# A change to a kernel

A Trainium2 kernel in Tile. Each change is traced through the code before it is run; then its result is given, and at the end why.

## The inputs

From the reference program:

~~~python
D_MODEL = 1024
BATCH = 1
SEQ = 256
DEPTH = 2
GRID_W = 64
CTX_LEN = 256
HEAD_DIM = 64
MIX_HEADS = D_MODEL // HEAD_DIM
A_Q_HEADS = MIX_HEADS // 2
A_KV_HEADS = A_Q_HEADS // 4
B_Q_HEADS = MIX_HEADS - A_Q_HEADS
B_KV_HEADS = B_Q_HEADS // 4
WINDOW = 128
BLOCK = 128
NA_ROWS = 8
NA_COLS = 16
NA_QCOLS = 16
NA_KCOLS = NA_QCOLS + NA_COLS
C_HEADS = D_MODEL // (2 * HEAD_DIM)
C_V_DIM = 2 * HEAD_DIM
D_FF = 4 * D_MODEL
ROPE_THETA = 10000.0
EPS = 1e-6
A_QW = A_Q_HEADS * HEAD_DIM
A_KVW = A_KV_HEADS * HEAD_DIM
B_QW = B_Q_HEADS * HEAD_DIM
B_KVW = B_KV_HEADS * HEAD_DIM
EVEN_WIDTHS = (A_QW, A_KVW, A_KVW, B_QW, B_KVW, B_KVW)
EVEN_IN = A_QW + 2 * A_KVW + B_QW + 2 * B_KVW
EVEN_OUT = A_QW + B_QW
C_QKW = C_HEADS * 2 * HEAD_DIM
C_VW = C_HEADS * C_V_DIM
ODD_IN = 2 * C_QKW + C_VW
A_HEADS = 6
A_NOPE = 64
A_ROPE = 32
A_V = 64
Q_LORA = 768
KV_LORA = 256
B_HEADS = 6
DILATED_PATTERNS = ((128, 1), (512, 4), (2048, 16))
C_HEADS_2 = 4
IDX_HEADS = 8
IDX_DIM = 64
def setup_inputs(seed=0):
    out = dict(first_inputs(seed))
    for name, value in second_inputs(seed + 1).items():
        if name != "x":
            out[name + "_2"] = value
    return out
def setup_inputs(seed=0):
    import zlib
    import numpy as np
    out = dict(_drawn_inputs(seed))
    spreads = {}
    factors = {'norm1_g': 5.11,
     'a_sink': 8.0,
     'b_rpb': 8.0,
     'lam_q1': 8.0,
     'lam_k1': 3.142,
     'lam_q2': 3.138,
     'subln_g': 6.192,
     'b_ada_2': 5.642,
     'q_norm_g_2': 8.0,
     'kv_norm_g_2': 8.0}
    for name, (base, spread) in spreads.items():
        noise = np.random.default_rng([zlib.crc32(name.encode()), seed]).standard_normal(out[name].shape)
        drawn = base * np.exp(spread * noise) if base else spread * noise
        out[name] = jnp.asarray(drawn.astype(out[name].dtype))
    for name, factor in factors.items():
        out[name] = (out[name] * factor).astype(out[name].dtype)
    return out
~~~

## The kernel

This version passes the check below. Parts that the changes do not touch are left out, as marked.

~~~python
import contextlib
import math
import numpy as np
import concourse.bass as bass
import concourse.tile as tile
from concourse import mybir
F32 = mybir.dt.float32
F32R = mybir.dt.float32r
I32 = mybir.dt.int32
AF = mybir.ActivationFunctionType
OP = mybir.AluOpType
AX = mybir.AxisListType
PSUM = bass.MemoryType.PSUM
# ... lines 14 to 19 left out
PACK = {}
# ... lines 21 to 63 left out
    for q0, c0, n in ((0, 0, 128), (128, 128, 256)):
# ... lines 65 to 77 left out
    def add(key, w, r0, nk, c0, nc_):
        plan.append((key, [(w[r0:r0 + 128 * nk, c0:c0 + nc_], 0, nc_)], nk, nc_))
    def group(key, w, c0, n=256):
# ... lines 81 to 96 left out
        for c0 in (0, 256):
            add("l0in", w, r0, 4, c0, 256)
    for c0 in (512, 768, 1024, 1280):
# ... lines 100 to 137 left out
        for hh in range(2):
# ... lines 139 to 149 left out
class Weights:
# ... lines 151 to 153 left out
        self.raws, self.ahead, self.bufs = raws, ahead, bufs
# ... lines 155 to 189 left out
    def get(self, key):
        i = self.i
        assert self.plan[i][0].startswith(key), (self.plan[i][0], key)
        end = len(self.plan)
        while self.i_split < min(end, i + 1 + self.ahead):
            while self.i_dma < min(end, self.i_split + self.raws):
                self._dma()
            self._split()
        self.i += 1
        return self.parts.pop(i)
def cols(c, n=128):
    return slice(n * c, n * c + n)
class Weave:
    def __init__(self):
        self.t, self.streams = 0.0, []
        self.done, self.free = {}, {}
    def spent(self, dur, key=None):
        self.t += dur
        if key is not None:
            self.done[key] = self.t
    def after(self, *keys):
        if any(k not in self.done for k, _ in keys):
            return None
        return max([0.0] + [self.done[k] + d for k, d in keys])
    def add(self, gen, first=False):
        s = [gen, next(gen, None)]
        if s[1] is not None:
            self.streams.insert(0, s) if first else self.streams.append(s)
# ... lines 218 to 235 left out
class Net:
    def __init__(self, nc, tc, A, out, pools):
        self.nc, self.tc, self.A, self.out = nc, tc, A, out
        self.sb, self.ps = pools
# ... lines 240 to 242 left out
    def k4(self, shape, dt=F32, name="k4"):
        return self.sb.tile(shape, dt, name=name, tag="K4", bufs=24)
# ... lines 245 to 251 left out
    def const(self, shape, dt=F32, name="c"):
        return self.sb.tile(shape, dt, name=name, tag=name, bufs=1)
# ... lines 254 to 262 left out
    def e(self, shape=(128, 512), dt=F32):
        return self.sb.tile(list(shape), dt, name="e", tag="e", bufs=6)
    def sm(self, shape, dt=F32):
        return self.sb.tile(list(shape), dt, name="sm", tag="sm", bufs=48)
    def psum(self, tag, shape=(128, 512)):
        bufs = {"mm": 4, "s": 2, "pt": 1, "om": 1}[tag]
        return self.ps.tile(list(shape), F32, name=tag, tag=tag, bufs=bufs)
    def mm3(self, ps, w, x, start, stop, skip=False):
        mm = self.nc.tensor.matmul
        mm(ps, w[0], x[0], start=start, stop=False, skip_group_check=skip)
        mm(ps, w[0], x[1], start=False, stop=False, skip_group_check=skip)
        mm(ps, w[1], x[0], start=False, stop=stop, skip_group_check=skip)
    def rsqrt(self, ss, n, scale, eps, pool=False):
# ... lines 276 to 281 left out
        V = self.nc.vector
# ... lines 283 to 287 left out
        for _ in range(3):
# ... lines 289 to 303 left out
    def after(self, dst, dep):
        self.nc.gpsimd.tensor_copy(dst[0:1, 0:1], dep[0:1, 0:1])
    def split(self, hi, lo, t, sh=None, lo_eng=None):
        nc = self.nc
        hf = hi.bitcast(F32)
        if sh is None:
            nc.scalar.copy(hi, t)
            return (lo_eng or nc.vector).tensor_tensor(lo, t, hf, op=OP.subtract)
        self.hi_op = nc.scalar.activation(hi, t, AF.Identity, bias=sh)
        return nc.vector.scalar_tensor_tensor(lo, t, sh, hf, op0=OP.add, op1=OP.subtract)
    def setup(self):
        nc, A = self.nc, self.A
        V = nc.vector
        self.ident = self.small(128)
# ... lines 318 to 333 left out
        def turn(t, name):
            p = self.psum("om")
            nc.tensor.transpose(p[:, :128], t, self.ident)
            t = self.small(128)
            V.tensor_copy(t, p[:, :128])
            return t
        v0 = rows(("c", "c_ctx", "c_2"))
        self.xin = []
        for nm in ("x", "ctx"):
# ... lines 343 to 352 left out
        th = self.sm([128, 24])
        nc.scalar.activation(th, vc[:, :24], AF.Tanh, scale=0.5)
        V.scalar_tensor_tensor(th, th, 1.0, vc[:, :24], op0=OP.add, op1=OP.mult)
        self.sc = self.small(24)
        V.tensor_scalar(self.sc, th, 0.5, None, op0=OP.mult)
# ... lines 358 to 375 left out
    def consts1(self, i, dep):
        names = (("perm", "cos", "sin"), ("maska", "maskb"), ("causal", "cos2", "sin2"))[i]
        c0, n = PACK[names[0]][0], sum(PACK[x][1] for x in names)
# ... lines 379 to 387 left out
        nc, A, V = self.nc, self.A, self.nc.vector
# ... lines 389 to 394 left out
    def lam(self):
        nc, A, V = self.nc, self.A, self.nc.vector
        lv = self.e([1, 256])
        for i, nm in enumerate(("lam_q1", "lam_k1", "lam_q2", "lam_k2")):
            nc.scalar.dma_start(lv[:, 64 * i:64 * i + 64], A[nm])
        s = self.sm([1, 2])
        pr = self.e([1, 64])
# ... lines 402 to 416 left out
    def ada_pe(self, w, g, dst, bias, bufs=4, ps="mm", dep=None):
# ... lines 418 to 431 left out
        pt = self.psum("om", [128, 2, 128])
# ... lines 433 to 435 left out
        for i, (dst, v, bias) in enumerate(items):
# ... lines 437 to 439 left out
        nc, V = self.nc, self.nc.vector
# ... lines 441 to 463 left out
    def start(self, first):
        nc, V, A = self.nc, self.nc.vector, self.A
# ... lines 466 to 468 left out
        def load(what):
            for o in what.split():
# ... lines 471 to 475 left out
                for part in range(2):
                    c0 = 1024 * part + 256 * q
# ... lines 478 to 484 left out
        ss = self.sm([128, 4])
# ... lines 486 to 493 left out
        def turn(r, k):
            pt = self.psum("s", [128, 2, 128])
            for t in range(2):
                nc.tensor.transpose(pt[:, t], self.xin[2 * r + t][:, cols(k)], self.ident)
            (nc.scalar.copy if k % 2 and r else V.tensor_copy)((self.hx, self.hc)[r][k], pt.rearrange("p a b -> p (a b)"))
# ... lines 499 to 644 left out
    def norm(self, l, which, r, h, a, ss=None):
        if ss is None:
            ss = self.sq_stats(h)
# ... lines 648 to 666 left out
    def wide_parts(self, key, a, k0, k1):
        mm = self.nc.tensor.matmul
# ... lines 669 to 714 left out
        nc, V = self.nc, self.nc.vector
# ... lines 716 to 739 left out
    def even_kv(self, wv, ab, pss):
        nc, V = self.nc, self.nc.vector
        kk = [self.k4([128, 2, 512], F32R, name="kp") for _ in range(2)]
        v = self.sb.tile([128, 4, 128], F32, name="v", tag="v", bufs=2)
        self.kk[ab], self.v[ab] = kk, v
        ts = []
        for ps in pss:
            t = self.e()
            nc.scalar.copy(t, ps)
            ts.append(t)
        t0 = wv.t
        def keys():
            t = ts[0]
            if ab == 0:
                yield lambda: max(t0 + 2, wv.free.get("om", 0))
                self.rope(t[:, 0:256])
                wv.spent(0.43)
                wv.free["om"] = wv.t + 1.4
            for kvh in range(2):
                own, oth = cols(kvh, 64), cols(1 - kvh, 64)
                d = kk[kvh]
                nc.scalar.copy(d[own, 0], t[own])
                V.tensor_tensor(d[own, 1], t[own], d[own, 0].bitcast(F32), op=OP.subtract)
                nc.scalar.copy(d[oth, 0], t[own])
                V.tensor_copy(d[oth, 1], d[own, 1].bitcast(F32))
            wv.done["k", ab] = wv.t
            yield lambda: max(t0 + 2 + 0.5, wv.free.get("pt", 0))
            pt = self.psum("pt", [128, 4, 128])
            for tt in range(4):
                nc.tensor.transpose(pt[:, tt], ts[1][:, cols(tt)], self.ident)
            V.tensor_copy(v, pt)
            wv.spent(0.43, ("v", ab))
            wv.free["pt"] = wv.t + 1.6
        wv.add(keys(), True)
    def even_wide(self, wv, a, use):
        pss = [self.psum("mm") for _ in range(2)]
        for kh in range(2):
            wh, wl = self.W.get("l0in")
            for k in range(4):
# ... lines 779 to 782 left out
                wv.spent(1.28)
                yield lambda: 0
        use(pss)
    def even_products(self, wv, a, dep):
# ... lines 787 to 791 left out
        def vectors(g):
# ... lines 793 to 795 left out
            wv.spent(4.0)
# ... lines 797 to 801 left out
        for op in "q0 q1 a2 kv a3 o0 a4 o1 a5 o2 o3".split():
# ... lines 803 to 810 left out
    def even_out(self, wv, g):
        wh, wl = self.W.get("l0out")
        ys = self.ys
        yield lambda: wv.after((("y", 3, 1), 1.5))
        for m in range(2):
            ps = self.psum("mm")
            for k in range(4):
                self.mm3(ps, (wh[:, k, cols(m)], wl[:, k, cols(m)]), (ys[k][:, 0], ys[k][:, 1]), k == 0, k == 3)
                wv.spent(0.64)
                yield lambda: 0
            for r, h in enumerate((self.hx, self.hc)):
# ... lines 822 to 833 left out
    def even_scores(self, ab, j, ctx, qt, us, q, kk):
        nc, V = self.nc, self.nc.vector
        kvh = j // 2
        nm = self.sm([128, 2])
        sm = self.sm([128, 2])
        es = []
        sink = self.nsink[:, 2 * j:2 * j + 2]
        if ctx:
# ... lines 842 to 846 left out
            V.tensor_reduce(nm, s2, axis=AX.X, op=OP.max, negate=True)
            if ab == 0:
                V.tensor_tensor(nm, nm, sink, op=OP.min)
        for hh in range(2):
            c = slice(hh, hh + 1)
            if ctx:
                e = self.e([128, 256])
                nc.scalar.activation(e, s2[:, hh], AF.Exp, bias=nm[:, c], accum_out=sm[:, c])
                es.append(e)
# ... lines 856 to 860 left out
            if qt == 0:
                b, ev, sv = (us[hh][:, 128:640] if ab else self.K["maska"][:, 256:768]), e, s
            else:
                b = us[hh] if ab else self.masks
# ... lines 865 to 867 left out
            V.tensor_tensor_reduce(ev, sv, b, -1.0, sink[:, c] if ab == 0 else 3.0e38,
                                   op0=OP.add, op1=OP.min, accum_out=nm[:, c])
            nc.scalar.activation(e, e, AF.Exp, bias=nm[:, c], scale=-1.0, accum_out=sm[:, c])
            es.append(e)
        if ab == 0:
            d = self.sm([128, 2])
            V.tensor_tensor(d, nm, sink, op=OP.subtract)
            nc.scalar.activation(d, d, AF.Exp)
            V.tensor_tensor(sm, sm, d, op=OP.add)
        rs = self.sm([128, 2])
        V.reciprocal(rs, sm)
        return es, rs
    def even_heads(self, wv):
        units = [(ab, j, ctx, qt) for ab in range(2) for j in range(4) for ctx in (False, True) for qt in range(2)]
        us = None
        for n, (ab, j, ctx, qt) in enumerate(units):
            need = [(("q", ab, j), 4), (("k", ab), 4)]
            if n:
                need.append((("s", n - 1), 2.6))
            if n > 1:
                need.append((("b", n - 2), 0.0))
            yield lambda: wv.after(*need)
            if not ctx and qt == 0:
                self.ys[4 * ab + j] = self.k4([128, 2, 512], F32R, name="y")
                us = None if ab == 0 else [self.fill_u(2 * j + hh) for hh in range(2)]
            q = {j: self.q[ab, j]}
            es, rs = self.even_scores(ab, j, ctx, qt, us, q, self.kk[ab])
            wv.spent(0.43 if ctx else 0.86, ("s", n))
            wv.add(self.even_values(wv, n, ab, j, ctx, qt, es, rs), True)
    def even_values(self, wv, n, ab, j, ctx, qt, es, rs):
        nc, V = self.nc, self.nc.vector
        nkt = 2 if ctx else 4
        yield lambda: wv.after((("s", n), 4 - 1.5 * ctx), (("v", ab), 1.0), *([(("b", n - 1), 0.0)] if n else []))
        PT = self.sb.tile([128, nkt, 2, 128], F32, name="PT", tag="PT", bufs=2)
        for hh, e in enumerate(es):
            yield lambda: wv.free.get("pt", 0)
            V.tensor_scalar(e, e, rs[:, hh:hh + 1], None, op0=OP.mult)
            pt = self.psum("pt", [128, nkt, 128])
            for kt in range(nkt):
                nc.tensor.transpose(pt[:, kt], e[:, cols(kt)], self.ident)
            if hh:
                nc.scalar.copy(PT[:, :, hh], pt)
            else:
                V.tensor_copy(PT[:, :, hh], pt)
            wv.spent(0.107 * nkt)
            wv.free["pt"] = wv.t + 1.6
        wv.done["b", n] = wv.t
        yield lambda: None if n and ("o", n - 1) not in wv.done else max(
            wv.done["b", n] + 1.6, wv.free.get("om", 0) if qt == 0 else 0)
        if qt == 0:
            self.o = self.psum("om", [128, 256])
        o = self.o
        for i in range(nkt):
            for hh in range(2):
                nc.tensor.matmul(o[64 * hh:64 * hh + 64, cols(qt)], self.v[ab][:, 4 - nkt + i, cols(j // 2, 64)],
                                 PT[:, i, hh], start=i == 0, stop=i == nkt - 1)
        wv.spent(0.22 * nkt / 2, ("o", n))
        wv.free["om"] = math.inf
        if qt:
            c = cols(int(ctx), 256)
            y = self.ys[4 * ab + j]
            self.split(y[:, 0, c], y[:, 1, c], o)
            wv.done["y", 4 * ab + j, int(ctx)] = wv.t
            wv.free["om"] = wv.t + 1.4
    def block1_l0(self):
        nc, V = self.nc, self.nc.vector
# ... lines 934 to 936 left out
        self.ub = [self.k4([128, 768], name="ub") for _ in range(2)]
        for u in self.ub:
            self.after(u, dep)
            nc.gpsimd.memset(u, 0.0)
        self.q, self.kk, self.v, self.ys = {}, {}, {}, {}
        wv = Weave()
# ... lines 943 to 947 left out
        ws = [self.W.get("l0out") for _ in range(4)]
        a = (self.feats(8, 512, F32R, "ahi"), self.feats(8, 512, F32R, "alo"))
        for r, h in enumerate((self.hx, self.hc)):
# ... lines 951 to 954 left out
        def done(r):
# ... lines 956 to 958 left out
        self.mlp0(a, done)
        return a1
    def mlp0(self, a, done):
        nc, V = self.nc, self.nc.vector
        hs = [self.hx, self.hc]
        hid = {}
        def relu2(e, m, ps):
            hh, hl = hid[e]
            r = self.e()
            nc.scalar.activation(r, ps, AF.Relu)
            t = self.e()
            V.scalar_tensor_tensor(t, ps, 0.0, r, op0=OP.max, op1=OP.mult)
            self.split(hh[m // 2][:, m % 2], hl[m // 2][:, m % 2], t, lo_eng=nc.gpsimd)
        jobs = self.ada_jobs()
        ends, turns = [], []
        for e in range(9):
            if e < 8:
                hid[e] = [[self.k4([128, 2, 512], F32R, name="hid") for _ in range(2)] for _ in range(2)]
                if e == 0:
                    self.wide("m0w1", a, lambda g, m, ps: relu2(e, 2 * g + m, ps), groups=2, order="x")
                else:
                    for g in range(2):
                        self.wide("m0w1", a, lambda _, m, ps: relu2(e, 2 * g + m, ps))
# ... lines 982 to 986 left out
            x = [[t[:, i] for t in part for i in range(2)] for part in hid.pop(e - 1)]
            if e == 8:
                ws = [self.W.get("m0w2") for _ in range(4)]
                for r, h in enumerate(hs):
# ... lines 991 to 994 left out
                    done(r)
            else:
                for g in range(4):
                    wh, wl = self.W.get("m0w2")
                    for m in range(2):
                        ps = self.psum("mm")
                        for k in range(4):
                            self.mm3(ps, (wh[:, k, cols(m)], wl[:, k, cols(m)]), (x[0][k], x[1][k]), k == 0, k == 3)
                        for r, h in enumerate(hs):
# ... lines 1004 to 1007 left out
    def mlp1(self, a):
        nc, V = self.nc, self.nc.vector
        hx = self.hx
        hid = {}
        def relu2(e, g, ps):
            hh, hl = hid[e]
            r = self.e()
            nc.scalar.activation(r, ps, AF.Relu)
# ... lines 1016 to 1018 left out
            self.split(hh[:, 2 * g:2 * g + 2], hl[:, 2 * g:2 * g + 2], tv, lo_eng=nc.gpsimd)
        acc = [[self.psum("mm") for _ in range(2)] for _ in range(2)]
# ... lines 1021 to 1027 left out
        for e in range(8):
            hid[e] = [self.k4([128, 4, 256], F32R, name="hid") for _ in range(2)]
            for g in range(2):
                relu2(e, g, self.narrow("m1w1", a, "s").rearrange("p a b -> p (a b)"))
            if e == 0:
                xt = [self.k4([128, 1024], name="xt") for _ in range(2)]
                for k in range(0, 8, 4):
                    for t in range(2):
                        pt = self.psum("om" if t else "pt", [128, 4, 128])
                        for kk in range(4):
                            nc.tensor.transpose(pt[:, kk], hx[k + kk][:, cols(t)], self.ident)
                        nc.scalar.copy(xt[t][:, 128 * k:128 * k + 512], pt)
# ... lines 1040 to 1043 left out
            for i in range(4):
                w = self.W.get("m1w2")
                for t in range(2):
                    product(e - 1, i, t, w)
            del hid[e - 1]
        ws = [self.W.get("m1w2") for _ in range(4)]
        hi4, lo4 = ([self.k4([128, 4, 256], F32R, name=n) for _ in range(2)] for n in ("ahi", "alo"))
        rstds = []
        for t in range(2):
            for i in (0, 2, 1, 3):
                product(7, i, t, ws[i])
            ss = self.sm([128, 2])
            x = xt[t]
            z = self.k4([128, 1024], name="z")
            for i in range(2):
# ... lines 1059 to 1062 left out
                nc.scalar.activation(junk, x[:, c], AF.Square, accum_out=ss[:, i:i + 1])
            s1 = self.sm([128, 1])
            V.tensor_tensor(s1, ss[:, 0:1], ss[:, 1:2], op=OP.add)
# ... lines 1066 to 1080 left out
    def turn_input(self, u, i, t, hi4, lo4):
        nc = self.nc
        pt = self.psum("s" if i else "pt", [128, 4, 128])
        for k in range(4):
            nc.tensor.transpose(pt[:, k], u[:, cols(k)], self.ident)
        hv, lv = (f[i][:, :, cols(t)] for f in (hi4, lo4))
        nc.scalar.copy(hv, pt)
# ... lines 1088 to 1090 left out
    def odd_q(self, wv, g, a):
        nc, V = self.nc, self.nc.vector
        qd = [self.k4([128, 2, 2, 256], F32R, name="qd") for _ in range(2)]
        self.qs[g] = qd
        ps = self.psum("mm", [128, 2, 256])
        for kh in range(2):
            wh, wl = self.W.get("l1q")
            for k in range(4):
# ... lines 1099 to 1102 left out
                wv.spent(0.64)
# ... lines 1104 to 1107 left out
        def rest():
            for hh in range(2):
                yield lambda: max(t0 + (8 if g < 2 else 2.2), wv.free.get("om", 0))
                self.rope(t[:, hh])
                wv.spent(0.43)
                wv.free["om"] = wv.t + 0.9
            for m in range(2):
                own, oth = cols(m, 64), cols(1 - m, 64)
                d = qd[m]
                nc.scalar.copy(d[own, :, 0], t[own])
                V.tensor_tensor(d[own, :, 1], t[own], d[own, :, 0].bitcast(F32), op=OP.subtract)
                nc.scalar.copy(d[oth, :, 0], t[own])
                V.tensor_tensor(d[oth, :, 1], t[own], d[own, :, 0].bitcast(F32), op=OP.subtract)
            wv.done["q", g] = wv.t
        wv.add(rest(), True)
    def odd_k(self, wv, g, a):
        nc, V = self.nc, self.nc.vector
        ks = [self.k4([128, 2, 512], F32R, name="ks") for _ in range(2)]
        self.ks[g] = ks
        pss = [self.psum("mm") for _ in range(2)]
        for kh in range(2):
            wh, wl = self.W.get("l1k")
            for k in range(4):
# ... lines 1131 to 1134 left out
                wv.spent(1.28)
                yield lambda: 0
        ts = []
        for ps in pss:
            t = self.e()
            nc.scalar.copy(t, ps)
            ts.append(t)
        t0 = wv.t
        def rest():
            for hh, t in enumerate(ts):
                yield lambda: max(t0 + 2.2 + 0.5 * hh, wv.free.get("om", 0))
                self.rope(t[:, 0:256])
                wv.spent(0.43)
                wv.free["om"] = wv.t + 0.9
                for m in range(2):
                    own, oth = cols(m, 64), cols(1 - m, 64)
                    d = ks[hh][:, m]
                    nc.scalar.copy(d[own], t[own])
                    V.tensor_tensor(d[oth], t[own], d[own].bitcast(F32), op=OP.subtract)
                wv.done["k", g, hh] = wv.t
        wv.add(rest(), True)
    def odd_v(self, wv, g, a):
        nc = self.nc
        pss = [self.psum("mm", [128, 2, 256]) for _ in range(2)]
        for kh in range(2):
            wh, wl = self.W.get("l1v")
            for k in range(4):
# ... lines 1162 to 1166 left out
                wv.spent(1.28)
# ... lines 1168 to 1170 left out
        nc.scalar.copy(v[:, 2:4], pss[1])
        self.vs[g] = v
        wv.done["v", g] = wv.t
    def odd_scores(self, g, hh, qt):
        nc, V = self.nc, self.nc.vector
        qd, ks = self.qs[g], self.ks[g]
        nm = self.sm([128, 2])
        sm = self.sm([128, 2])
        es = []
        for m in range(2):
            s = self.psum("mm" if g == 3 and qt and 1 else "s")
            for i in range(2):
                nc.tensor.matmul(s, qd[m][:, hh, i, cols(qt)], ks[hh][:, m], start=i == 0, stop=i == 1)
            V.tensor_reduce(nm[:, m:m + 1], s, axis=AX.X, op=OP.max, negate=True)
            e = self.e()
            nc.scalar.activation(e, s, AF.Exp, bias=nm[:, m:m + 1], accum_out=sm[:, m:m + 1])
            es.append(e)
        r = self.sm([128, 2])
        V.reciprocal(r, sm)
        cf = self.sm([128, 1])
        V.scalar_tensor_tensor(cf, sm[:, 0:1], self.nlam, r[:, 1:2], op0=OP.mult, op1=OP.mult)
        V.scalar_tensor_tensor(es[0], es[1], cf, es[0], op0=OP.mult, op1=OP.add)
        return es[0], r
    def odd_heads(self, wv):
        units = [(g, hh, qt) for g in range(4) for hh in range(2) for qt in range(2)]
        for n, (g, hh, qt) in enumerate(units):
            need = [(("q", g), 3), (("k", g, hh), 3)]
            if n:
                need.append((("s", n - 1), 2.6))
            if n > 1:
                need.append((("b", n - 2), 0.0))
            yield lambda: wv.after(*need)
            e, r = self.odd_scores(g, hh, qt)
            wv.spent(0.86, ("s", n))
            wv.add(self.odd_values(wv, n, g, hh, qt, e, r), True)
    def odd_values(self, wv, n, g, hh, qt, e, r):
        nc = self.nc
        need = [(("s", n), 6), (("v", g), 1.2)]
        if n:
            need.append((("b", n - 1), 1.6))
        yield lambda: wv.after(*need)
        if hh + qt == 0:
            self.on = self.k4([128, 2, 2, 128], name="on")
            self.ss = self.sm([128, 4])
        on, ss = self.on, self.ss
        pt = self.psum("pt", [128, 4, 128])
        for kt in range(4):
            nc.tensor.transpose(pt[:, kt], e[:, cols(kt)], self.ident)
        PT = self.sb.tile([128, 4, 128], F32, name="PT1", tag="PT", bufs=2)
        (nc.scalar.copy if qt else nc.vector.tensor_copy)(PT, pt)
        wv.spent(0.43, ("b", n))
        yield lambda: None if n and ("o", n - 1) not in wv.done else max(wv.done["b", n] + 1.6, wv.free.get("om", 0))
        o = self.psum("om", [128, 128])
        for kt in range(4):
            nc.tensor.matmul(o, PT[:, kt], self.vs[g][:, kt, cols(hh)], start=kt == 0, stop=kt == 3)
        d = on[:, hh, qt]
        nc.scalar.activation(d, o, AF.Copy, scale=r[:, 0:1])
        junk = self.e([128, 128])
        nc.scalar.activation(junk, d, AF.Square, accum_out=ss[:, 2 * hh + qt:2 * hh + qt + 1])
        wv.spent(0.86, ("o", n))
        wv.free["om"] = wv.t + 0.9
        if hh + qt == 2:
            wv.add(self.odd_norm(wv, g, on, ss), True)
    def odd_norm(self, wv, g, on, ss):
        nc, V = self.nc, self.nc.vector
        rstd = self.rsqrt(ss, 4, 1.0 / 128, 1e-6)
        y = self.k4([128, 2, 2, 256], F32R, name="yo")
        self.ys[g] = y
        for hh in range(2):
# ... lines 1240 to 1243 left out
        for hh in range(2):
            yield lambda: t0 + 6 + 0.4 * hh
            pt = self.psum("pt", [128, 2, 128])
            for qt in range(2):
                nc.tensor.transpose(pt[:, qt], on[:, hh, qt], self.ident)
            pf = pt.rearrange("p a b -> p (a b)")
            nc.scalar.activation(y[:, 0, hh], pf, AF.Copy, scale=self.subg)
            V.scalar_tensor_tensor(y[:, 1, hh], pf, self.subg, y[:, 0, hh].bitcast(F32), op0=OP.mult, op1=OP.subtract)
            wv.spent(0.21)
        wv.done["y", g] = wv.t
    def odd_out(self, wv):
        for kh in range(2):
            ws = [self.W.get("l1out") for _ in range(4)]
            pss = {}
            for p0, p1 in (((0, 2), (2, 4)) if kh else ((0, 4),)):
                yield lambda: wv.after((("y", 2 * kh + (p1 - 1) // 2), 1.3))
                x = [[self.ys[2 * kh + k // 2][:, p, k % 2] if 2 * kh + k // 2 in self.ys else None for k in range(4)]
                     for p in range(2)]
                for g, (wh, wl) in enumerate(ws):
                    if p0 == 0:
                        pss[g] = self.psum("mm", [128, 2, 256])
                    for k in range(p0, p1):
                        for m in range(2):
                            self.mm3(pss[g][:, m], (wh[:, k, cols(m)], wl[:, k, cols(m)]), (x[0][k], x[1][k]),
                                     k == 0 and m == 0, k == 3, skip=True)
                        wv.spent(0.64)
                        yield lambda: 0
                    if p1 == 4:
                        for m in range(2):
                            self.resid(1, 16, 2 * g + m, 0, self.hx, pss[g][:, m])
    def odd_products(self, wv, a):
        yield lambda: 0
        for kind, g in (("q", 0), ("q", 1), ("k", 0), ("v", 0), ("k", 1), ("v", 1),
                        ("q", 2), ("k", 2), ("v", 2), ("q", 3), ("k", 3), ("v", 3)):
            yield from {"q": self.odd_q, "k": self.odd_k, "v": self.odd_v}[kind](wv, g, a)
        yield from self.odd_out(wv)
    def block1_l1(self, a):
        self.qs, self.ks, self.vs, self.ys = {}, {}, {}, {}
        wv = Weave()
        wv.add(self.odd_heads(wv))
        wv.add(self.odd_products(wv, a))
        wv.run()
        a = (self.feats(8, 256, F32R, "ahi"), self.feats(8, 256, F32R, "alo"))
        self.norm(1, 2, 0, self.hx, a)
        return a
    SEGS = ((0, 128, 0), (128, 256, 1))
    def e2(self, n):
        return self.sb.tile([128, n], F32, name="e2", tag="e2", bufs=8)
# ... lines 1292 to 1313 stand in the diff
        t = wv.t
        for i in range(8):
            t += 3.0
            yield lambda: t
            for c0, n, qt in self.SEGS:
                c = slice(c0, c0 + n)
                m8 = self.sm([128, 8])
                V.max(m8, sc[:, c])
                V.match_replace(sc[:, c], m8, sc[:, c], MARK)
        V.tensor_scalar(sel, sc, MARK, NEG, op0=OP.is_gt, op1=OP.mult)
# ... lines 1324 to 1379 stand in the diff
        vabc = [self.k4([128, 1024], name="vabc") for _ in range(2)]
        gain = self.k4([128, 1024], name="lgain")
        self.after(gain, a[0][0].bitcast(F32))
        nc.sync.dma_start(gain[:, 0:768], A["q_norm_g_2"][l].partition_broadcast(128))
        nc.sync.dma_start(gain[:, 768:1024], A["kv_norm_g_2"][l].partition_broadcast(128))
        lat = [self.k4([128, 1024], name="lat") for _ in range(2)]
        cst = [self.sm([128, 4]) for _ in range(2)]
        wi = self.sm([128, 2, 8])
        pss = {}
        def token_step(i, t, w):
            key, k0, nk, n = steps[i]
            if k0 == 0:
                pss[t, key] = self.psum("mm" if key < 2 else "s", [128, n])
            ps = pss[t, key]
            for k in range(nk):
                kk = k0 + k
                self.mm3(ps, (a[0][kk][:, cols(t)], a[1][kk][:, cols(t)]), (w[0][:, k], w[1][:, k]), kk == 0, kk == 7)
            if k0 + nk < 8:
                return
            if key == 2:
                nc.scalar.copy(vabc[t][:, 384:768], ps[:, 0:384])
                V.tensor_scalar(wi[:, t], ps[:, 384:392], 8.0 ** -0.5, None, op0=OP.mult)
            elif key == 3:
                nc.scalar.copy(vabc[t][:, 768:1024], ps)
            else:
# ... lines 1405 to 1407 left out
                for j in range(key + 1):
                    cc = slice(256 * j, 256 * j + 512 // (key + 1))
                    nc.scalar.activation(junk[:, cc], ps[:, cc], AF.Square, accum_out=cst[t][:, key + j:key + j + 1])
# ... lines 1411 to 1421 left out
        for i in range(len(steps) + LAG):
            if i < len(steps):
                ws[i] = self.W.get(("b2c", "b2c", "b2vb", "b2vc")[steps[i][0]])
                token_step(i, 0, ws[i])
            if i >= LAG:
                token_step(i - LAG, 1, ws.pop(i - LAG))
# ... lines 1428 to 1430 left out
        chi4, clo4 = ([self.k4([128, 4, 256], F32R, name=n) for _ in range(2)] for n in ("chi", "clo"))
        chi, clo = ([t[:, i] for t in f for i in range(4)] for f in (chi4, clo4))
        for t in range(2):
            for i in range(2):
                pt = self.psum("om" if i else "pt", [128, 4, 128])
                for k in range(4):
                    nc.tensor.transpose(pt[:, k], lat[t][:, 512 * i + 128 * k:512 * i + 128 * k + 128], self.ident)
                hv, lv = (f[i][:, :, cols(t)] for f in (chi4, clo4))
                nc.scalar.copy(hv, pt)
# ... lines 1440 to 1443 left out
        lng, lnb = (self.row(A[nm][l], last_lo) for nm in ("ln_g_2", "ln_b_2"))
# ... lines 1445 to 1452 left out
        yt = self.feats(8, 256, name="yt")
        sg = self.feats(8, 256, name="sg")
        yh, yl = self.feats(8, 256, F32R, "yh"), self.feats(8, 256, F32R, "yl")
        qb, kb = (self.k4([128, 3, 256], name="qkb") for _ in range(2))
        mk = self.k4([128, 2, 256], name="misc")
        ki, kr = mk[:, 1], mk[64:96, 0]
        qi = self.k4([128, 4, 256], name="qi")
        sel = self.sb.tile([128, 384], F32, name="sel", tag="sel", bufs=1)
        qa = [self.k4([96, 3, 256], name="qa") for _ in range(2)]
        ka = [self.k4([96, 3, 256], name="ka") for _ in range(2)]
        qkc = self.k4([128, 4, 256], name="qkc")
        wv = Weave()
        def one(key):
            wh, wl = self.W.get(key)
            ps = self.psum("mm", [128, 256])
            for k in range(8):
                self.mm3(ps, (wh[:, k], wl[:, k]), (a[0][k], a[1][k]), k == 0, k == 7)
                if k % 2:
                    wv.spent(0.71)
                    yield lambda: 0
            return ps
        def two(key):
            ps = self.psum("mm", [128, 2, 256])
            for kh in range(2):
                wh, wl = self.W.get(key)
                for k in range(4):
                    kk = 4 * kh + k
                    for m in range(2):
                        self.mm3(ps[:, m], (wh[:, k, cols(m)], wl[:, k, cols(m)]), (a[0][kk], a[1][kk]),
                                 kk == 0 and m == 0, kk == 7, skip=True)
                    wv.spent(0.71)
                    yield lambda: 0
            return ps
        def dilated(i):
            ps = yield from one("b2qb")
            nc.scalar.mul(qb[:, i], ps, 0.125)
            ps = yield from one("b2kb")
            nc.scalar.copy(kb[:, i], ps)
            wv.done["dil", i] = wv.t
        def gate(g):
            ps = yield from two("b2g")
            for m in range(2):
                k = 2 * g + m
                th = self.e2(256)
                nc.scalar.activation(th, ps[:, m], AF.Tanh, scale=0.5)
                V.scalar_tensor_tensor(sg[k], th, 1.0, ps[:, m], op0=OP.add, op1=OP.mult)
                wv.add(gated(k), True)
        def gated(k):
# ... lines 1501 to 1507 stand in the diff
            ps = yield from one("b2misc")
            nc.scalar.copy(ki[0:64], ps[0:64])
            V.tensor_copy(ki[64:128], ps[0:64])
            nc.scalar.copy(kr, ps[64:96])
            self.rope2(kr, ps, 1.0)
            yield from dilated(1)
            for g in range(2):
                ps = yield from two("b2qi")
                nc.scalar.copy(qi[:, 2 * g:2 * g + 2], ps)
                wv.done["qi", g] = wv.t
            yield from dilated(2)
            wh, wl = self.W.get("b2uk")
            for i in range(3):
                ps = self.psum("mm", [128, 256])
                for k in range(2):
                    self.mm3(ps, (wh[:, k, cols(i)], wl[:, k, cols(i)]), (chi[6 + k], clo[6 + k]), k == 0, k == 1)
                for hh in range(2):
                    h = 2 * i + hh
                    (V.tensor_copy if hh else nc.scalar.copy)(ka[h // 3][0:64, h % 3], ps[cols(hh, 64)])
                wv.spent(0.71)
                yield lambda: 0
            wh, wl = self.W.get("b2uv")
            for t in range(2):
                ps = self.psum("mm", [128, 384])
                for k in range(2):
                    self.mm3(ps, (chi[6 + k][:, cols(t)], clo[6 + k][:, cols(t)]), (wh[:, k], wl[:, k]), k == 0, k == 1)
                nc.scalar.copy(vabc[t][:, 0:384], ps)
                wv.spent(1.05)
                yield lambda: 0
            for hh in range(2):
                w2 = [self.W.get("b2uq") for _ in range(3)]
                V.tensor_copy(ka[hh][64:96], kr.unsqueeze(1).to_broadcast([32, 3, 256]))
                for i in range(3):
                    ps = self.psum("mm", [128, 256])
                    for k in range(6):
                        wh, wl = w2[k // 2]
                        self.mm3(ps, (wh[:, k % 2, cols(i)], wl[:, k % 2, cols(i)]), (chi[k], clo[k]), k == 0, k == 5)
                        if k % 2:
                            wv.spent(0.71)
# ... lines 1547 to 1549 left out
                    wv.done["lat", 3 * hh + i] = wv.t
# ... lines 1551 to 1553 left out
            nc.scalar.copy(qkc[:, 2:4], ps)
            wv.done["qkc"] = wv.t
            for g in (2, 1, 0, 3):
                yield from gate(g)
        def table(h, add=None):
            b = self.sb.tile([128, 384], F32, name="bb", tag="bb", bufs=3)
            if h < 3 and l == 0:
                self.after(b, qb[:, 0])
# ... lines 1562 to 1565 left out
        units = []
        for h in range(6):
            p = cols(h % 2, 64)
            units.append(([("dil", h // 2)], lambda t, h=h, p=p: qb[p, h // 2, t], lambda t, h=h, p=p: kb[p, h // 2, t],
                          lambda kt, h=h: vabc[kt][:, 384 + 64 * h:448 + 64 * h], lambda h=h: table(h), yt[3 + h // 2]))
        for h in range(6):
            units.append(([("lat", h)], lambda t, h=h: qa[h // 3][:, h % 3, t], lambda t, h=h: ka[h // 3][:, h % 3, t],
                          lambda kt, h=h: vabc[kt][:, 64 * h:64 * h + 64],
                          lambda: (lambda qt: tri[:, 128:256] if qt == 0 else tri), yt[h // 2]))
        for h in range(4):
            p = cols(h % 2, 64)
            units.append((["qkc", "sel"], lambda t, h=h, p=p: qkc[p, h // 2, t], lambda t, h=h, p=p: qkc[p, 2 + h // 2, t],
                          lambda kt, h=h: vabc[kt][:, 768 + 64 * h:832 + 64 * h], lambda h=h: table(6 + h, sel),
                          yt[6 + h // 2]))
        wv.add(self.block2_heads(wv, units))
        wv.add(self.indexer(wv, qi, ki, wi, sel))
        wv.add(products())
        wv.run()
        z = [self.k4([128, 1024], name="z") for _ in range(2)]
        if l == 0:
            hi4, lo4 = ([self.k4([128, 4, 256], F32R, name=n) for _ in range(2)] for n in ("ahi", "alo"))
            hi, lo = ([t[:, i] for t in f for i in range(4)] for f in (hi4, lo4))
        mvs = []
        st = self.sb.tile([128, 2, 2, 6], F32, name="st", tag="st", bufs=1)
        def out_tok(g, t, ws):
            ps = self.psum("mm")
            for i, (wh, wl) in enumerate(ws):
                for k in range(2):
                    kk = 2 * i + k
                    self.mm3(ps, (yh[kk][:, cols(t)], yl[kk][:, cols(t)]), (wh[:, k], wl[:, k]), kk == 0, kk == 7)
# ... lines 1596 to 1615 left out
        for g in range(2):
            ws = [self.W.get("b2o") for _ in range(4)]
# ... lines 1618 to 1623 left out
        def resid(t, dep):
# ... lines 1625 to 1631 left out
            nc.scalar.activation(z[t], z[t], AF.Identity, bias=nb, scale=r2)
# ... lines 1633 to 1636 left out
    def rope2(self, x, ps, scale):
        nc = self.nc
        t = self.e([128, 256])[64:96]
        nc.vector.scalar_tensor_tensor(t, ps[96:128], scale, self.K["sin2"][96:128], op0=OP.mult, op1=OP.mult)
# ... lines 1641 to 1646 left out
def build(nc, tc, A, out, stop=9):
    with tc.tile_pool(name="sb", bufs=1) as sb, tc.tile_pool(name="ps", bufs=1, space=PSUM) as ps:
        net = Net(nc, tc, A, out, (sb, ps))
# ... lines 1650 to 1675 left out
~~~

## The check

Each version is built for the chip and then run in the instruction-level simulator with its race detector on. The run must end, and the outputs must be finite and agree with the reference within bounds. A version can fail by a data race, a semaphore race, a deadlock, NaN or inf, wrong values, a read of memory that it has not written, or a refusal by the build. The simulator fills memory that was never written with NaN and refuses most reads of bytes that still belong to an earlier tile. Tile gives a tile its slot at its first write; tiles of one tag take their slots in the order in which the code first writes them, while other ready work may be reordered; a deadlock over slots is found when the kernel is built. The race detector takes semaphore waits and drains, with what follows from them, as order. Queue order serves between TensorE's matmuls and transposes, except in the row-tile case below; on another engine it does not order a compute instruction's write after an earlier compute instruction's read, whatever the distance. It also counts as data races, when nothing orders them, two engines on one PSUM bank and 32-partition quadrant, reads included; two matmuls from different row tiles of one tiling mode into one bank and quadrant; and two Pool instructions in which different Q7 cores both read or both write the same 16 partitions, the cores being counted from each operand's start partition. A wait on an engine's compute instruction covers its earlier compute instructions. Most reads of SBUF or PSUM bytes last written under another tensor's name are refused, padding included.

## Change 1, to the kernel above

~~~diff
--- before.py
+++ after.py
@@ -1292,22 +1292,25 @@
     def indexer(self, wv, qi, ki, w, sel):
         nc, V = self.nc, self.nc.vector
         sc = self.sb.tile([128, 384], F32, name="score", tag="score", bufs=1)
-        for h in range(8):
-            need = [(("qi", h // 4), 2.5)] + ([(("ix", h - 1), 1.8)] if h else [])
+        for hp in range(4):
+            need = [(("qi", hp // 2), 2.0)] + ([(("ix", hp - 1), 2.2)] if hp else [])
             yield lambda: wv.after(*need)
-            pr = cols(h % 2, 64)
-            s = self.psum("s", [128, 384])
+            ss = [self.psum("mm", [128, 384]) for _ in range(2)]
             for c0, n, qt in self.SEGS:
-                nc.tensor.matmul(s[:, c0:c0 + n], qi[pr, h // 2, cols(qt)], ki[pr, 0:n], start=True, stop=True)
-            r = self.e2(384)
-            nc.scalar.activation(r, s, AF.Relu, scale=0.125)
-            for c0, n, qt in self.SEGS:
-                if h == 0:
-                    V.tensor_scalar(sc[:, c0:c0 + n], r[:, c0:c0 + n], w[:, qt, h:h + 1], None, op0=OP.mult)
-                else:
-                    V.scalar_tensor_tensor(sc[:, c0:c0 + n], r[:, c0:c0 + n], w[:, qt, h:h + 1], sc[:, c0:c0 + n],
-                                           op0=OP.mult, op1=OP.add)
-            wv.spent(0.65, ("ix", h))
+                for hh in range(2):
+                    pr = cols(hh, 64)
+                    nc.tensor.matmul(ss[hh][:, c0:c0 + n], qi[pr, hp, cols(qt)], ki[pr, 0:n], start=True, stop=True)
+            for hh in range(2):
+                h = 2 * hp + hh
+                r = self.e2(384)
+                nc.scalar.activation(r, ss[hh], AF.Relu, scale=0.125)
+                for c0, n, qt in self.SEGS:
+                    if h == 0:
+                        V.tensor_scalar(sc[:, c0:c0 + n], r[:, c0:c0 + n], w[:, qt, h:h + 1], None, op0=OP.mult)
+                    else:
+                        V.scalar_tensor_tensor(sc[:, c0:c0 + n], r[:, c0:c0 + n], w[:, qt, h:h + 1], sc[:, c0:c0 + n],
+                                               op0=OP.mult, op1=OP.add)
+            wv.spent(0.5, ("ix", hp))
         tri = self.K["causal"][:, 128:256]
         for c0 in (0, 256):
             V.scalar_tensor_tensor(sc[:, c0:c0 + 128], tri, FILL / NEG, sc[:, c0:c0 + 128], op0=OP.mult, op1=OP.add)
@@ -1324,56 +1327,63 @@
         wv.done["sel"] = wv.t
     def block2_heads(self, wv, units):
         nc, V = self.nc, self.nc.vector
-        biases = {}
-        for n, (need, qf, kf, vf, bias, yt) in enumerate(units):
-            need = [(x, 3.0) for x in need] + ([(("s", n - 1), 2.0)] if n else []) + ([(("b", n - 2), 0.0)] if n > 1 else [])
+        np_ = len(units) // 2
+        bias, es, PTs = {}, {}, {}
+        def start(p):
+            if p < np_ and p not in bias and all(x in wv.done for u in units[2 * p:2 * p + 2] for x in u[0]):
+                bias[p] = [u[4]() for u in units[2 * p:2 * p + 2]]
+        def scores(p):
+            us = units[2 * p:2 * p + 2]
+            start(p)
+            nm, sm = self.sm([128, 2, 2]), self.sm([128, 2, 2])
+            ss = [self.psum("s", [128, 384]) for _ in range(2)]
+            e = [self.e2(384) for _ in range(2)]
+            for c0, w, qt in self.SEGS:
+                for hh, u in enumerate(us):
+                    nc.tensor.matmul(ss[hh][:, c0:c0 + w], u[1](cols(qt)), u[2](slice(0, w)), start=True, stop=True)
+            for hh in range(2):
+                b = bias[p][hh]
+                for c0, w, qt in self.SEGS:
+                    V.tensor_tensor_reduce(e[hh][:, c0:c0 + w], ss[hh][:, c0:c0 + w], b(qt), -1.0, 3.0e38, op0=OP.add,
+                                           op1=OP.min, accum_out=nm[:, hh, qt:qt + 1])
+                    nc.scalar.activation(e[hh][:, c0:c0 + w], e[hh][:, c0:c0 + w], AF.Exp, bias=nm[:, hh, qt:qt + 1],
+                                         scale=-1.0, accum_out=sm[:, hh, qt:qt + 1])
+            for hh in range(2):
+                rs = self.sm([128, 2])
+                V.reciprocal(rs, sm[:, hh])
+                for c0, w, qt in self.SEGS:
+                    V.tensor_scalar(e[hh][:, c0:c0 + w], e[hh][:, c0:c0 + w], rs[:, qt:qt + 1], None, op0=OP.mult)
+            es[p] = e
+            del bias[p]
+            start(p + 1)
+        def turn(p):
+            PT = PTs[p] = self.sb.tile([128, 3, 2, 128], F32, name="PT2", tag="PT", bufs=2)
+            for hh, e in enumerate(es.pop(p)):
+                pt = self.psum("mm" if hh else "pt", [128, 3, 128])
+                for i in range(3):
+                    nc.tensor.transpose(pt[:, i], e[:, cols(i)], self.ident)
+                (nc.scalar.copy if hh else V.tensor_copy)(PT[:, :, hh], pt)
+        def values(p):
+            PT = PTs.pop(p)
+            o = self.psum("om", [128, 256])
+            for qt in range(2):
+                for kt in range(qt + 1):
+                    for hh in range(2):
+                        nc.tensor.matmul(o[64 * hh:64 * hh + 64, cols(qt)], units[2 * p + hh][3](kt), PT[:, qt + kt, hh],
+                                         start=kt == 0, stop=kt == qt)
+            nc.scalar.copy(units[2 * p][5], o)
+            wv.done["y", p] = wv.t
+        for p in range(np_ + 2):
+            need = [(x, 2.0) for u in units[2 * p:2 * p + 2] for x in u[0]]
+            need += [(("s", p - 1), 6.0 if p <= np_ else 2.0)] if p else []
             yield lambda: wv.after(*need)
-            for m in (n, n + 1):
-                if m < len(units) and m not in biases and all(x in wv.done for x in units[m][0]):
-                    biases[m] = units[m][4]()
-            b = biases.pop(n)
-            nm = self.sm([128, 2])
-            sm = self.sm([128, 2])
-            s = self.psum("s", [128, 384])
-            e = self.e2(384)
-            for c0, w, qt in self.SEGS:
-                nc.tensor.matmul(s[:, c0:c0 + w], qf(cols(qt)), kf(slice(0, w)), start=True, stop=True)
-                V.tensor_tensor_reduce(e[:, c0:c0 + w], s[:, c0:c0 + w], b(qt), -1.0, 3.0e38, op0=OP.add, op1=OP.min,
-                                       accum_out=nm[:, qt:qt + 1])
-                nc.scalar.activation(e[:, c0:c0 + w], e[:, c0:c0 + w], AF.Exp, bias=nm[:, qt:qt + 1], scale=-1.0,
-                                     accum_out=sm[:, qt:qt + 1])
-            wv.spent(0.65, ("s", n))
-            wv.add(self.block2_values(wv, n, e, sm, vf, units[n - n % 2][3], yt), True)
-    def block2_values(self, wv, n, e, sm, vf, vf0, yt):
-        nc, V = self.nc, self.nc.vector
-        hh = n % 2
-        yield lambda: wv.after((("s", n), 4.0), *([(("b", n - 1), 0.0)] if n else []))
-        yield lambda: wv.free.get("pt", 0)
-        if hh == 0:
-            self.PT2 = self.sb.tile([128, 3, 2, 128], F32, name="PT2", tag="PT", bufs=2)
-        PT = self.PT2
-        rs = self.sm([128, 2])
-        V.reciprocal(rs, sm)
-        for c0, w, qt in self.SEGS:
-            V.tensor_scalar(e[:, c0:c0 + w], e[:, c0:c0 + w], rs[:, qt:qt + 1], None, op0=OP.mult)
-        pt = self.psum("pt", [128, 3, 128])
-        for i in range(3):
-            nc.tensor.transpose(pt[:, i], e[:, cols(i)], self.ident)
-        (nc.scalar.copy if hh else V.tensor_copy)(PT[:, :, hh], pt)
-        wv.spent(0.33, ("b", n))
-        wv.free["pt"] = wv.t + 1.3
-        if hh == 0:
-            return
-        yield lambda: max(wv.done["b", n] + 1.4, wv.free.get("om", 0))
-        o = self.psum("om", [128, 256])
-        for qt in range(2):
-            for kt in range(qt + 1):
-                for h2, v in enumerate((vf0, vf)):
-                    nc.tensor.matmul(o[64 * h2:64 * h2 + 64, cols(qt)], v(kt), PT[:, qt + kt, h2],
-                                     start=kt == 0, stop=kt == qt)
-        nc.scalar.copy(yt, o)
-        wv.spent(0.9, ("y", n // 2))
-        wv.free["om"] = wv.t + 1.2
+            if 0 < p <= np_:
+                turn(p - 1)
+            if p < np_:
+                scores(p)
+            if p > 1:
+                values(p - 2)
+            wv.spent(2.4 if 1 < p < np_ else 1.2, ("s", p))
     def block2_layer(self, l, a, resid):
         nc, V, A = self.nc, self.nc.vector, self.A
         tri = self.K["causal"]
@@ -1501,7 +1511,7 @@
             yield lambda: wv.after((("y", k + 3 if k < 3 else k - 3 if k < 6 else k), 0.0))
             th = self.e2(256)
             V.scalar_tensor_tensor(th, sg[k], 0.5, yt[k], op0=OP.mult, op1=OP.mult)
-            self.split(yh[k], yl[k], th, lo_eng=nc.gpsimd)
+            self.split(yh[k], yl[k], th, lo_eng=V if k > 5 else nc.gpsimd)
         def products():
             yield lambda: 0
             yield from dilated(0)
~~~

### Trace

1. The diff, hunk by hunk.
- Hunk 1, `indexer`: eight trips become four. The PSUM tile goes from one tag `s` tile to two tag `mm` tiles of [128, 384]. Matmuls alternate `hh`. The key `("ix", h)` becomes `("ix", hp)`.
- Hunk 2, `block2_heads`: sixteen units become eight pairs, with `start`, `scores`, `turn` and `values` run in one generator. `block2_values` and its `wv.free` waits go. Tags touched are `s` (2), `e2` (8), `bb` (3), `PT` (2), `pt` (1), `mm` (4), `om` (1) and `sm` (48).
- Hunk 3, `gated`: the low half of the split moves from GpSimd to VectorE for `k > 5`.

2. Indexer indices. The old code used `qi[pr, h // 2]` with `pr = cols(h % 2, 64)`. The new code has `h = 2 * hp + hh`, so `qi[pr, hp]` with `pr = cols(hh, 64)` names the same rows. The need `("qi", hp // 2)` is 0, 0, 1, 1, and `qi[:, 2 * g:2 * g + 2]` writes indices 0-1 and then 2-3, so the writer precedes in the trace. `h == 0` initialises both segments of `sc` before any add. The last trip, hp = 3, reads `qi[pr, 3]` and `w[:, qt, 7:8]`, both in range.

3. Do the alternating matmuls put two row tiles into one bank? hh = 0 contracts over partitions 0-63 and hh = 1 over 64-127, so they are different row tiles that can run together. They write `ss[0]` and `ss[1]`, separate tiles from `ss = [self.psum("mm", [128, 384]) for _ in range(2)]`. A tile takes 1536 bytes of a 2048-byte bank, and PSUM tiles are padded to a bank. Within one bank both segments come from the same row tile. The Trainium skill's PSUM page makes different row tiles in one bank × quadrant the collision; here the banks differ.

4. Can a recycled bank bring the row tiles together, say `ss[1]` of hp = 1 in the slot of `ss[0]` of hp = 0? The slot is freed only after the ACT Relu `nc.scalar.activation(r, ss[hh], ...)`, which itself waits for the PE. The new matmul waits for that read, and through it for the older matmuls. The same chain covers an `mm` slot passed between `products()` and the indexer.

5. Does `start=True` on the second segment lose the first? It clears status bits of the bank and leaves data alone. Each segment is one complete matmul with `stop=True`, so nothing accumulates later. This holds in `scores` as well.

6. `scores(p)`. For p = 0 the units are heads 0 and 1 of the dilated set, `qb[0:64]` and `qb[64:128]`, again two row tiles into two `s` tiles. Pair 3 is `qa`/`ka` with 96 partitions, one tile mode per matmul. Both `s` slots are taken at once; the products use only `mm`, and the next pair waits for the VectorE `tensor_tensor_reduce` reads. All matmuls are written before the VectorE reads, and Tile orders these reads after the matmuls into the same tile's bank. That reduce has one PSUM input and one SBUF input, which is legal.

7. Statistics. `nm` and `sm` are [128, 2, 2]; the four columns are each written once through `[:, hh, qt:qt + 1]`. `V.reciprocal(rs, sm[:, hh])` reads two written columns. The scaling now stands in `scores`, before the transposes in `turn`, as the product order requires.

8. The trip counts. np_ = 8, so p runs 0 to 9.
- p = 0: scores(0).
- p = 1: turn(0), scores(1).
- p = 2: turn(1), scores(2), values(0).
- p = 7: turn(6), scores(7), values(5).
- p = 8: `units[16:18]` is empty, need is `("s", 7)`; turn(7), values(6).
- p = 9: need `("s", 8)`, set at p = 8; values(7).

Every pair is scored, turned and consumed once. `es.pop`, `PTs.pop` and `del bias[p]` each find their key.

9. Slots in trace order.
- `PT`: at turn(p-1) PT p-2 still lives and PT p-3 was read one trip earlier, so 2 of 2.
- `e2`: turn(p-1) consumes two before scores(p) takes two; `r` and `th` are consumed in their own step, so well under 8.
- `bb`: `start(p + 1)` comes after the last reads of pair p's tables. Two live plus a third fits; the fourth waits for reads already written earlier.
- `mm`: `products` holds one across yields, the indexer needs two, `turn` one that it drains at once. At most three of four must coexist.
- `pt` and `om` are drained in the step that takes them.

With each tag's first writes in trace order, the earliest unfinished instruction can always get its slot, so no cycle shows here.

10. Bias prefetch. `start` requires both units' needs to be in `wv.done`. For pair 6 that includes `"sel"`, so `table(6, sel)` cannot be traced before the indexer ends. The first three tables are still h = 0, 1, 2, matching `if h < 3 and l == 0`, and `qb[:, 0]` is written because `("dil", 0)` is done. The rest of `table` is left out.

11. `values`. `o` is split over partitions 0-63 and 64-127; M = 64 covers two quadrants each. For qt = 1 the groups hh = 0 and 1 interleave, but their start flags clear different quadrants. `PT[:, qt + kt, hh]` uses slots 0; 1, 2, matching the segment layout (0,128) and (128,384). Contraction is over 128 partitions, a single row tile.

12. Removed waits. `wv.free` was trace-time pacing; `("b", n)` also kept a pair's two halves in trace order, which the loop in `turn` now does; the waits themselves come from Tile's dependencies. `("y", p)` is still set for p = 0..7: pairs 0-2 fill yt[3..5], pairs 3-5 yt[0..2], pairs 6-7 yt[6..7]. That agrees with `k + 3 if k < 3 else k - 3 if k < 6 else k`, so `gated` wakes after its writer.

13. Could the changed weave order break the 24 `K4` slots? `yh`/`yl` are first written in `gated`, after the gates at the end of `products`, when `chi`/`clo` have had their printed last reads. `y` 0 is set at p = 2 after scores(2), so `qb` and `kb` have been read for the last time by then. The `feats` and `row` allocations are left out, so the full sum cannot be formed; the printed order shows no new holder.

14. Hunk 3. `V` is bound in `block2_layer`. VectorE subtract of SBUF tiles into F32R is what `split` does by default, and all operands start at partition 0. One engine's work moves; the dependency on `hi` is tracked.

15. Weighing. No index, shape or key fault was found. The riskiest new access is the adjacent pair of matmuls from row tiles 0 and 64; `ss = [self.psum(...) for _ in range(2)]` gives each its own bank and closes it. The residual doubt is slot pressure in unseen lines. The forecast is that the version passes.

Verdict before the run: it passes the check (chance of passing: 80 in 100).

### Result

The version passed the check. It also gave the right result on a Trainium2 chip.

## Why change 1 passed

A near version read memory that it had not written, or went out of bounds:

~~~text
RuntimeError: Attempt to read data for sbuf tensor qa_10577 (id: 1612) accessed memory that's potentially conflicting with
  - tmp_10560 (line 244, 
~~~

From that version to this one:

~~~diff
--- before.py
+++ after.py
@@ -1331,5 +1331,5 @@
         bias, es, PTs = {}, {}, {}
         def start(p):
-            if p < np_ and p not in bias and all(x in wv.done for x in units[2 * p][0]):
+            if p < np_ and p not in bias and all(x in wv.done for u in units[2 * p:2 * p + 2] for x in u[0]):
                 bias[p] = [u[4]() for u in units[2 * p:2 * p + 2]]
         def scores(p):
@@ -1375,5 +1375,5 @@
             wv.done["y", p] = wv.t
         for p in range(np_ + 2):
-            need = [(x, 2.0) for x in units[2 * p][0]] if p < np_ else []
+            need = [(x, 2.0) for u in units[2 * p:2 * p + 2] for x in u[0]]
             need += [(("s", p - 1), 6.0 if p <= np_ else 2.0)] if p else []
             yield lambda: wv.after(*need)
~~~

The easiest place to break is the readiness wait. A pair now reads two heads in one step, and the `lat` units have one key per head: `wv.done["lat", 3 * hh + i]` is set once per head, while each of the two units reads its own `qa[h // 3][:, h % 3]`. In the other two groups both units of a pair need the same keys (`("dil", h // 2)`, or `"qkc"` with `"sel"`), so only the three `lat` pairs depend on which unit is asked.

The line that keeps it right is `need = [(x, 2.0) for u in units[2 * p:2 * p + 2] for x in u[0]]`. `Weave.after` returns None while any key is missing, so both heads are written in program order before `scores(p)` reads them.

The near version waited on `units[2 * p][0]` alone. Its message refuses a read of `qa_10577` whose bytes conflict with `tmp_10560`: `qa` was read before being written over an earlier tile's bytes. The head is not named. Likely it is the odd head of a `lat` pair. The matching change in `start` matters less, because a `lat` bias is only `tri`. The deciding rule, no read of bytes still owned by an earlier tile, comes from the check and the message. The version with the wait on both units passed the check and ran right on the chip.

The trace in hindsight. The forecast was right. Steps 3 and 4 soundly close the row-tile risk, step 3 through separate banks and step 4, for a recycled bank, through the wait for the ACT Relu read, and steps 8 to 12 recount correctly: ten trips, eight pairs, each scored, turned and consumed once. The real risk was met only in part. Step 10 noted that `start` "requires both units' needs", but for the bias prefetch, and step 8 looked at `need` only for p = 8 and 9. No step followed `("lat", h)` and `("lat", h + 1)` to the reads of `qa`. Step 13 and the closing doubt on slots rested on left-out `feats` and `row` lines; the pass settles that for this version.

To carry over. When a software-pipelined loop merges two units into one step, check that the step waits on the readiness keys of both units, above all where each unit has its own key and its operand tile is written piecewise.
